# A change to a kernel

A Trainium2 kernel in raw Bass. Each change is traced through the code before it is run; then its result is given, and at the end why.

## The inputs

From the reference program:

~~~python
D_MODEL = 1024
BATCH = 1
SEQ = 1024
DEPTH = 1
DEC_BATCH = 8
DEC_SEQ = 1
PAST_LEN = 256
PAGE_SIZE = 128
HEAD_DIM = 64
DIL_PAIRS = ((128, 1), (512, 4), (2048, 16))
N_DIL = 3
H_G = D_MODEL // 256
N_A_HEADS = N_DIL * H_G
H_B = D_MODEL // 128
A_W = N_A_HEADS * HEAD_DIM
B_W = H_B * HEAD_DIM
N_IN = 3 * A_W + 3 * B_W + 2 * D_MODEL
BLK = 128
Q_BLK = 128
ALIBI_MAX = 8.0
SB_BIAS_INIT = -6.0
N_GROUPS = 4
E_PER = 8
N_EXPERTS = N_GROUPS * E_PER
TOP_K = 2
D_EXPERT = D_MODEL // 2
PLE_DIM = 256
EPS = 1e-6
kernel_name = 'dilated_stickbreak_hmoe_decoder_step'
_drawn_inputs = setup_inputs
def setup_inputs(seed: int = 0) -> dict:
    key = jax.random.key(seed)
    ks = iter(jax.random.split(key, 40))
    nrm = lambda shape, scale: jax.random.normal(next(ks), shape, jnp.float32) * scale
    gain = lambda shape: 1.0 + nrm(shape, 0.02)
    n_pages = PAST_LEN // PAGE_SIZE
    used = DEC_BATCH * n_pages
    n_pool = used + max(1, used // 4)
    page_table = jax.random.permutation(next(ks), n_pool)[:used].reshape(DEC_BATCH, n_pages).astype(jnp.int32)
    return {
        'x_prompt': nrm((BATCH, SEQ, D_MODEL), 1.0),
        'x_sample': nrm((DEC_BATCH, DEC_SEQ, D_MODEL), 1.0),
        'cache_win1': nrm((DEPTH, DEC_BATCH, min(DIL_PAIRS[0][0], PAST_LEN), 2, H_G, HEAD_DIM), 1.0),
        'cache_win2': nrm((DEPTH, DEC_BATCH, min(DIL_PAIRS[1][0], PAST_LEN), 2, H_G, HEAD_DIM), 1.0),
        'cache_win3': nrm((DEPTH, DEC_BATCH, min(DIL_PAIRS[2][0], PAST_LEN), 2, H_G, HEAD_DIM), 1.0),
        'cache_sb': nrm((DEPTH, n_pool, PAGE_SIZE, 2, H_B, HEAD_DIM), 1.0),
        'page_table': page_table,
        'p_prompt': nrm((DEPTH, BATCH, SEQ, PLE_DIM), 1.0),
        'p_sample': nrm((DEPTH, DEC_BATCH, DEC_SEQ, PLE_DIM), 1.0),
        'g_mix': gain((DEPTH, D_MODEL)),
        'w_in': nrm((DEPTH, D_MODEL, N_IN), D_MODEL ** -0.5),
        'w_oa': nrm((DEPTH, H_G * HEAD_DIM, D_MODEL), (H_G * HEAD_DIM) ** -0.5),
        'w_ob': nrm((DEPTH, B_W, D_MODEL), B_W ** -0.5),
        'b_sb': SB_BIAS_INIT + nrm((DEPTH, H_B), 0.5),
        'w_out': nrm((DEPTH, D_MODEL, D_MODEL), D_MODEL ** -0.5),
        'g_moe': gain((DEPTH, D_MODEL)),
        'w_rg': nrm((DEPTH, D_MODEL, N_GROUPS), D_MODEL ** -0.5),
        'b_rg': nrm((DEPTH, N_GROUPS), 0.01),
        'w_re': nrm((DEPTH, D_MODEL, N_GROUPS * E_PER), D_MODEL ** -0.5),
        'b_re': nrm((DEPTH, N_GROUPS * E_PER), 0.01),
        'w_up': nrm((DEPTH, N_EXPERTS, D_MODEL, D_EXPERT), D_MODEL ** -0.5),
        'w_gate': nrm((DEPTH, N_EXPERTS, D_MODEL, D_EXPERT), D_MODEL ** -0.5),
        'w_down': nrm((DEPTH, N_EXPERTS, D_EXPERT, D_MODEL), D_EXPERT ** -0.5),
        'g_ple': gain((DEPTH, D_MODEL)),
        'w_pg': nrm((DEPTH, D_MODEL, D_MODEL), D_MODEL ** -0.5),
        'w_pp': nrm((DEPTH, PLE_DIM, D_MODEL), PLE_DIM ** -0.5),
        'g_final': gain((D_MODEL,)),
    }
def setup_inputs(seed=0):
    import zlib
    import numpy as np
    out = dict(_drawn_inputs(seed))
    spreads = {}
    factors = {'g_mix': 2.838,
     'b_sb': 2.972,
     'b_rg': 24.183,
     'b_re': 13.815,
     'g_ple': 59.159,
     'g_final': 7.838,
     'cache_sb': 8.0,
     'g_moe': 3.97}
    for name, (base, spread) in spreads.items():
        noise = np.random.default_rng([zlib.crc32(name.encode()), seed]).standard_normal(out[name].shape)
        drawn = base * np.exp(spread * noise) if base else spread * noise
        out[name] = __import__('jax').numpy.asarray(drawn.astype(out[name].dtype))
    for name, factor in factors.items():
        out[name] = (out[name] * factor).astype(out[name].dtype)
    return out
~~~

## The kernel

This version passes the check below. Parts that the changes do not touch are left out, as marked.

~~~python
from contextlib import ExitStack
import concourse.bass as bass
from concourse import mybir
F32 = mybir.dt.float32
F32R = mybir.dt.float32r
I32 = mybir.dt.int32
ALU = mybir.AluOpType
ACT = mybir.ActivationFunctionType
AX = mybir.AxisListType.X
P = 128
D = 1024
KD = D // P
SEQ = 1024
DEC = 8
NT = SEQ + DEC
QT = SEQ // P
TT = QT + 1
HD = 64
N_DIL, H_G, H_B = 3, 4, 8
DIL = ((128, 1), (512, 4), (2048, 16))
A_W = N_DIL * H_G * HD
B_W = H_B * HD
QKV = 3 * A_W + 3 * B_W
N_IN = QKV + 2 * D
CHUNKS = QKV // P
CA, CB = A_W // P, B_W // P
# ... lines 27 to 41 left out
NB = MAXBLK + MAXBLK % 2
# ... lines 43 to 47 left out
SLOPES = [2.0 ** (-8.0 * (h + 1) / (N_DIL * H_G)) for h in range(N_DIL * H_G)]
def need(eng, sem, value):
    if not isinstance(value, int) or value > 0:
        eng.wait_ge(sem, value)
# ... lines 52 to 69 left out
class Ahead:
    def __init__(self, g, hold, sem):
        flat2 = g["u2"][:, :, :].rearrange("p t d -> p (t d)")
        u = g["u"][:, :, :].rearrange("p k n -> p (k n)")
        GW = H_G * HD
        HALF = 2 * DEC * GW
# ... lines 76 to 78 left out
        self.kq = hold("c_kq", [P, DEC, self.PG, B_W])
        flat = self.kq[:, :, :, :].rearrange("p b x n -> p (b x n)")
        by_token = lambda t: t.rearrange("p (x b n) -> p x b n", x=2, b=DEC)
# ... lines 82 to 87 stand in the diff
        self.ek_in = [sem(f"e_k_in{b}") for b in range(DEC)]
        self.gw_in = [sem(f"g_w_in{j}") for j in range(2)]
        self.pages = g["cache_sb"].rearrange("a n k c h d -> (a n) k c (h d)")
        self.tok = g["ztok"][SEQ:NT, :]
# ... lines 92 to 110 left out
def norm_and_project(nc, g, x_of):
    ctx = ExitStack()
    with ctx:
# ... lines 114 to 121 stand in the diff
        zd = flat2[0:DEC, TT * D - 2 * P:TT * D].rearrange("p (b n) -> p b n", b=2)
        turn_ps = [ctx.enter_context(nc.psum_tensor(f"p_turn{j}", [P, KD, P], F32)) for j in range(2)]
# ... lines 124 to 131 left out
        acc_full, zc_full, tail_full, tail_read, tp_full, zk_full, wh_full, wl_full, uh_full, ul_full = map(sem, (
# ... lines 133 to 146 left out
        uh, ul, ident, zT, ztok = g["uh"], g["ul"], g["ident"], g["zT"], g["ztok"]
        win_v = g["w_in"].rearrange("a (k p) n -> p (a k) n", p=P)
        zt_v = ztok[0:SEQ, :].rearrange("(t p) n -> p t n", p=P)
        block = ctx.enter_context(nc.Block())
        PASSES = CHUNKS // 2
        QUERIES = (CA + CB) // 2
        KEPT = PASSES - QUERIES
# ... lines 154 to 169 left out
        def final(it):
            return isinstance(it, int) and it == PASSES - 1
# ... lines 172 to 174 left out
        def _(sp):
# ... lines 176 to 190 left out
            def ahead(n):
# ... lines 192 to 205 left out
                if n == 3:
# ... lines 207 to 210 left out
                    for x in range(N_DIL):
                        a.query(sp, x, a.kq_in)
                        a.own_row(sp, a.Q, 0, x, a.kq_in)
# ... lines 214 to 219 stand in the diff
                pe.wait_ge(zc_full, it * 2 * NSPLIT + (b + 1) * NSPLIT)
                for n, (t0, m) in enumerate(GROUPS if kept else ()):
                    need(pe, zk_full, it * 4 + (2 * b + n - 1 - 4 * QUERIES))
# ... lines 223 to 225 left out
                need(pe, tail_read, it * 2 + (b - 1))
                if not (final(it) and b == 1):
                    pe.wait_ge(zc_full, it * 2 * NSPLIT + (b + 1) * NSPLIT + 1)
                pe.transpose(tail[b], zc[:, b, SEQ:NT], ident[:, :]).then_inc(tail_full, 1)
            def chunk_part(b, s, ks):
                t = slice(s * NS, (s + 1) * NS)
                for k in ks:
                    last = products(pe, acc[b * NSPLIT + s][:, 0:NS], wh[:, b, k, :], wl[:, b, k, :],
# ... lines 234 to 243 left out
            def first_chunks():
# ... lines 245 to 248 left out
                for n, (s, b, h) in enumerate(parts):
# ... lines 250 to 252 left out
                    if h == 0:
                        pe.wait_ge(wl_full, b + 1)
# ... lines 255 to 259 left out
            def step(it, shift, kept):
# ... lines 261 to 264 left out
                for b in range(2):
                    need(pe, zc_full, (it - 1) * 2 * NSPLIT + (b + 1) * NSPLIT)
                    need(pe, tail_read, it * 2 + (b - 2))
                    pe.wait_ge(wl_full, it * 2 + (b + 1))
# ... lines 269 to 277 left out
        def _(act):
            def cut(it, b):
                act.wait_ge(w_in[b], it * 16 + 16)
                if isinstance(it, int) and it == 1:
                    act.wait_ge(acc_full, 2 * NSPLIT - 1 + b)
                else:
                    need(act, acc_full, (it - 1) * 2 * NSPLIT + (b + 1) * NSPLIT)
                act.activation(wh[:, b, :, :], w[:, b, :, :], ACT.Copy).then_inc(wh_full, 1)
# ... lines 286 to 299 left out
            for t in range(TT):
# ... lines 301 to 305 left out
                act.activation(uh[:, :, t * P:t * P + r], turn_ps[t % 2][:, :, 0:r], ACT.Copy).then_inc(uh_full, 1)
                if t in (1, 2):
                    cut(0, t - 1)
            def step(it, shift, kept):
                for b in range(2):
                    need(act, tail_full, it * 2 + (b - 1))
                    need(act, z_out[b], it * 16)
                    for s in range(NSPLIT):
# ... lines 314 to 316 left out
                            act.wait_ge(acc_full, it * 2 * NSPLIT + (b * NSPLIT + s + 1))
                        act.activation(zc[:, b, s * NS:(s + 1) * NS], acc[b * NSPLIT + s][:, 0:NS],
# ... lines 319 to 324 stand in the diff
                                  zc[:, b, :]).then_inc(z_out[b], 16)
            each_pass(act, step)
            for b in range(2):
                act.wait_ge(z_out[b], PASSES * 16)
        @block.vector
        def _(dve):
            def cut(it, b):
                dve.wait_ge(wh_full, it * 2 + (b + 1))
                dve.tensor_tensor(wl[:, b, :, :], w[:, b, :, :], wh[:, b, :, :], ALU.subtract).then_inc(wl_full, 1)
# ... lines 334 to 349 left out
            def low(t):
                r, at = rows(t), slice(t * P, t * P + rows(t))
                dve.wait_ge(uh_full, t + 1)
                dve.tensor_tensor(ul[:, :, at], turn_ps[t % 2][:, :, 0:r], uh[:, :, at], ALU.subtract).then_inc(ul_full, 1)
# ... lines 354 to 357 left out
            for t in range(TT + 1):
# ... lines 359 to 369 left out
                if t in (2, 3):
                    cut(0, t - 2)
            def step(it, shift, kept):
# ... lines 373 to 378 stand in the diff
                        need(dve, k_out[b], it * 16)
                    for n, (t0, m) in enumerate(GROUPS if kept else ()):
                        dve.wait_ge(tp_full, it * 4 + (2 * b + n + 1 - 4 * QUERIES))
                        dve.tensor_copy(zk[:, b, t0:t0 + m, :], tp[n][:, :, :]).then_inc(zk_full, 1)
                    dve.wait_ge(tail_full, it * 2 + (b + 1))
                    dve.tensor_copy(zd[:, b, :], tail[b]).then_inc(tail_read, 1)
            each_pass(dve, step)
        @block.gpsimd
        def _(pool):
# ... lines 388 to 390 left out
                               base=0, pattern=[[-1, P]], channel_multiplier=1).then_inc(g["ident_set"], 1)
# ... lines 392 to 398 stand in the diff
                        pool.dma_start(zt_v[:, :, at], zk[:, b, :, :]).then_inc(k_out[b], 16)
                    pool.wait_ge(tail_read, it * 2 + (b + 1))
                    pool.dma_start(ztok[SEQ:NT, at], zd[:, b, :]).then_inc(k_out[b], 16)
# ... lines 402 to 406 left out
        p_, x = (it, j - lag) if j >= lag else (it - 1, j - lag + size)
# ... lines 408 to 419 left out
def window_rows(g):
    ztok = g["ztok"]
    GW = H_G * HD
# ... lines 423 to 431 left out
def stick_and_gates(nc, g, c0):
    ctx = ExitStack()
    with ctx:
        sb = lambda n, s, d=F32: ctx.enter_context(nc.sbuf_tensor(n, s, d))
        sem = lambda n: ctx.enter_context(nc.semaphore(n))
# ... lines 437 to 441 left out
        AB, KB, HALF = 7, 4, 512
# ... lines 443 to 446 left out
        CHUNK = M * NSPLIT
# ... lines 448 to 450 left out
        bias = (g["opening"]["bias"], sb("s_bias", [P, 2]))
# ... lines 452 to 457 left out
        gw = g["opening"]["gw"]
        gwh = sb("s_g_wh", [P, 2, KD, P], F32R)
        gwl = sb("s_g_wl", [P, 2, KD, P], F32R)
        gate = g["spare"]
        S = ps("s_S", [P, 2, HALF])
# ... lines 463 to 471 left out
        gw_in = g["opening"]["gw_in"]
        g_out = g["stick_out"]
        gwh_full, gwl_full, acc_full, gate_full = map(sem, ("s_wh_full", "s_wl_full", "s_acc_full", "s_gate_full"))
        ident, zT, ztok, obT, uh, ul, gT = (g[n] for n in ("ident", "zT", "ztok", "obT", "uh", "ul", "gT"))
# ... lines 476 to 508 left out
        ahead = CHUNK
# ... lines 510 to 518 left out
        def _(sp):
# ... lines 520 to 526 left out
            def load_gate(c):
                need(sp, gwl_full, c)
                sp.dma_start(gw[:, :, :], win_v[:, :, QKV + (c0 + c) * P:QKV + (c0 + c + 1) * P]).then_inc(gw_in, 16)
# ... lines 530 to 546 left out
        def _(pe):
# ... lines 548 to 579 left out
            def gates(m0, m1):
                for m in range(m0, m1):
# ... lines 582 to 587 left out
                    kk, part = divmod(x, 3)
# ... lines 589 to 606 left out
        def _(act):
            def cut(c):
                act.wait_ge(gw_in, 16 * (c + 1))
                need(act, acc_full, (c - 1) * NSPLIT)
                act.activation(gwh[:, c % 2, :, :], gw[:, :, :], ACT.Copy).then_inc(gwh_full, 1)
# ... lines 612 to 621 left out
            for s in range(LAST + 1):
# ... lines 623 to 630 left out
                if s < U and piece(s // 2, s % 2) > 0:
                    st, c = divmod(s, 2)
                    p_, n = st // QT, piece(st, c)
                    cols = slice(c * HALF, c * HALF + n)
                    if st % QT == 0 and c == 0:
                        act.wait_ge(minus_full, p_ + 1)
                    for b in range(2):
# ... lines 638 to 641 left out
                        act.activation(keep[:, u % KB, cols], S[:, b, 0:n], ACT.Sigmoid, scale=-SCALE,
                                       bias=minus[:, p_ % 2, b:b + 1]).then_inc(sig_full, 1)
                        if c == 0 and u >= AB:
                            act.wait_ge(tp_full, first[u - AB] + count[u - AB])
                        act.activation(take[:, u % AB, cols], S[:, b, 0:n], ACT.Sigmoid, scale=SCALE,
                                       bias=bias[p_ % 2][:, b:b + 1]).then_inc(sig_full, 1)
# ... lines 648 to 670 left out
        def _(dve):
            def cut(c):
                dve.wait_ge(gwh_full, c + 1)
                dve.tensor_tensor(gwl[:, c % 2, :, :], gw[:, :, :], gwh[:, c % 2, :, :],
                                  ALU.subtract).then_inc(gwl_full, 1)
# ... lines 676 to 679 left out
            for s in range(LAST + 1):
# ... lines 681 to 694 left out
                if live(s, TURN):
# ... lines 696 to 699 left out
                    dve.tensor_tensor(aT[:, u % 2, t0 * P:(t0 + m) * P], tp[(first[u] + count[u] - 1) % 2][:, 0:m * P],
                                      seen[:, HALF - m * P:HALF], ALU.mult).then_inc(edge_read, 1)
# ... lines 702 to 707 left out
def dilated(nc, g):
    ctx = ExitStack()
    with ctx:
        sb = lambda n, s, d=F32: ctx.enter_context(nc.sbuf_tensor("d_" + n, s, d))
        sem = lambda n: ctx.enter_context(nc.semaphore("d_" + n))
# ... lines 713 to 715 left out
        UNITS = 2 * QT
        TOTAL = PAIRS * UNITS
        HALF = SEQ // 2
        BAND = 2 * P
# ... lines 720 to 742 left out
        START = [sum(width(y) for y in range(u)) for u in range(UNITS + 1)]
# ... lines 744 to 768 left out
        v = sb("v", [P, N_DIL, QT, P])
        boh = sb("boh", [P, CB, NT], F32R)
        bol = sb("bol", [P, CB, NT], F32R)
        woh = sb("woh", [P, 2, CB, P], F32R)
        wol = sb("wol", [P, 2, CB, P], F32R)
        wo = g["m_w"]
        kept_y = g["spare"]
        row = sb("row", [P, 2, START[UNITS]])
        pT = sb("pT", [P, 2, 2, 512])
        bias = sb("bias", [P, H_G, N_DIL, BAND])
        acc = sb("acc", [P, PAIRS, SEQ])
        inv = sb("inv", [P, PAIRS, SEQ])
# ... lines 781 to 784 left out
        total = sb("total", [P, PAIRS, 2, QT])
        mrows = sb("mrows", [ROWS, PAIRS, 2, P])
# ... lines 787 to 794 stand in the diff
        yacc = ps("yacc", [P, 512])
        nat_ps = O[0:ROWS, P:2 * P]
# ... lines 797 to 799 left out
        drawn, kept, bias_step, bias_set = map(sem, ("drawn", "kept", "bias_step", "bias_set"))
# ... lines 801 to 804 left out
            "nat_full", "nat_kept", "far_full", "sum_full", "total_step", "inv_full", "inv_kept"))
        pT_full = [sem(f"pT_full{b}") for b in range(2)]
# ... lines 807 to 812 stand in the diff
        m_in = [[sem(f"m_in{p_}{n}") for n in range(2)] for p_ in range(PAIRS)]
        n_out = [[sem(f"n_out{p_}{n}") for n in range(2)] for p_ in range(PAIRS)]
        n_in = [[sem(f"n_in{p_}{n}") for n in range(2)] for p_ in range(PAIRS)]
        ident, zT, ztok, oaT, obT, ybT = g["ident"], g["zT"], g["ztok"], g["oaT"], g["obT"], g["ybT"]
# ... lines 817 to 825 left out
        def load_qk(eng, p_, x):
            c = x * PAIRS + p_
            eng.dma_start(q[:, x, :], zT[c, :, 0:SEQ]).then_inc(qk_in[p_][x], 16)
            eng.dma_start(k[:, x, :], zT[CA + c, :, 0:SEQ]).then_inc(qk_in[p_][x], 16)
        def load_v(eng, p_, xs):
            for x in xs:
                c = 2 * A_W + (x * PAIRS + p_) * P
                if x == 0:
                    eng.dma_start(v[:, x, :, :], ztok[0:SEQ, c:c + P].rearrange("(t p) n -> p t n", p=P))\
                        .then_inc(v_in[p_], 16)
                else:
                    for h in range(2):
                        eng.dma_start(v[:, x, h * STRIDE:(h + 1) * STRIDE, :],
                                      ztok[h * HALF:(h + 1) * HALF, c:c + P]
                                      .rearrange("(n r) c -> n r c", r=STRIDE)).then_inc(v_in[p_], 16)
        @block.sync
        def _(sp):
# ... lines 843 to 848 left out
            def classes_out(p_, src, at, dst, out_sem, in_sem):
                for b in range(2):
# ... lines 851 to 857 stand in the diff
                    natural_out(p_)
# ... lines 859 to 864 left out
                    sp.wait_ge(row_full, 2 * (p_ + 1) * UNITS)
# ... lines 866 to 869 left out
                    else:
                        sp.wait_ge(o_full, UNITS)
                        load_v(sp, 1, [1, 2])
                for p_ in range(PAIRS):
                    sp.wait_ge(p_full, 2 * (p_ + 1) * UNITS)
# ... lines 875 to 878 left out
                    for b in range(2):
                        sp.dma_start(inv[b * HD:(b + 1) * HD, p_, :],
                                     maxes[p_, 3, b, :].unsqueeze(0).broadcast_to([HD, SEQ])).then_inc(n_in[p_][1], 16)
        @block.gpsimd
        def _(pool):
            clear(pool, g["past_sems"])
            pool.iota(dist[:, :], pattern=[[-1, BAND]], base=P, channel_multiplier=1).then_inc(drawn, 1)
            pool.wait_ge(bias_step, 3)
            for x in range(N_DIL):
                pool.affine_select(out=md[:, x, :], in_=md[:, x, :], compare_op=ALU.is_ge, fill=NEG, base=P,
                                   pattern=[[-1, BAND]], channel_multiplier=1).then_inc(kept, 1)
            for x in range(2):
                pool.wait_ge(kept, x + 1)
                pool.affine_select(out=md[:, x, :], in_=md[:, x, :], compare_op=ALU.is_ge, fill=NEG,
                                   base=REACH[x] - P, pattern=[[1, BAND]], channel_multiplier=-1).then_inc(kept, 1)
# ... lines 894 to 905 stand in the diff
            def scores(a):
                p_, u = place(a)
# ... lines 908 to 914 stand in the diff
                        last = pe.matmul(S[a % 2][b][:, c:c + m * P], q[h, x, queries(u)], k[h, x, keys(u, x, m)],
# ... lines 916 to 919 left out
            def turn(a):
                p_, u = place(a)
                for b in range(2):
                    pe.wait_ge(p_full, 2 * a + b + 1)
                    need(pe, pT_full[b], a)
                    for t in range(width(u) // P):
                        c = START[u] + t * P
                        last = pe.transpose(tp[b][:, t * P:(t + 1) * P], row[:, b, c:c + P], ident[:, :])
# ... lines 928 to 962 left out
            def natural_rows(p_):
                pe.wait_ge(row_full, 2 * (p_ * UNITS + QT))
# ... lines 965 to 974 left out
            def other_part(s):
                for m in range(first_m[s], first_m[s] + plan[s]):
                    piece, x = divmod(m, M)
                    c, t = piece // NSPLIT, slice(piece % NSPLIT * NS, (piece % NSPLIT + 1) * NS)
                    kk, n = divmod(x, 3)
# ... lines 980 to 982 left out
                    if piece == 0 and n == 0:
                        pe.wait_ge(bol_full, kk + 1)
# ... lines 985 to 1010 left out
        def _(act):
# ... lines 1012 to 1014 left out
            def weight_high(c):
                act.wait_ge(wo_in[c % 2], 16 * (c // 2 + 1))
                need(act, yacc_full, (c - 1) * NSPLIT)
                act.activation(woh[:, c % 2, :, :], wo[:, c % 2, :, :], ACT.Copy).then_inc(woh_full, 1)
            def keep(piece):
# ... lines 1020 to 1022 left out
                act.activation(kept_y[:, c % 2, n * NS:(n + 1) * NS], yacc[:, 0:NS], ACT.Copy).then_inc(y_full, 1)
                if n == 0 and 1 <= c and c + 3 < KD:
                    load_weight(c + 3)
                if n == NSPLIT - 1:
                    if c + 2 < KD:
# ... lines 1028 to 1039 stand in the diff
                load_weight(c)
            for c in range(2):
                act.wait_ge(g["stick_out"][c], 16 * ((2 * KD - DECODE_GATES + 1 - c) // 2))
            for s in range(LAST):
                if s in evict_at:
                    keep(evict_at[s])
                if s in at_evict and place(at_evict[s])[1] < QT:
# ... lines 1047 to 1049 left out
                    act.activation(acc[:, p_, queries(u)], O[:, 0:P], ACT.Copy).then_inc(oa_read, 1)
                if s in at_turn:
# ... lines 1052 to 1055 left out
                    act.activation(pT[:, a % 2, 1, 0:n], tp[1][:, 0:n], ACT.Copy).then_inc(pT_full[1], 1)
                if s in at_exp:
# ... lines 1058 to 1060 left out
                    for b in range(2):
                        r = row[:, b, START[u]:START[u + 1]]
                        act.activation(r, r, ACT.Exp, scale=SCALE, bias=one(nm, p_, b, u),
# ... lines 1064 to 1067 left out
        def _(dve):
            dve.wait_ge(drawn, 1)
            for x in range(N_DIL):
                if x < 2:
                    dve.tensor_scalar(md[:, x, :], dist[:, :], -8.0 * DIL[x][1], None, ALU.mult).then_inc(bias_step, 1)
                else:
                    dve.tensor_scalar(rest[:, :], dist[:, :], OTHER - 1, None, ALU.bitwise_and).then_inc(bias_set, 1)
                    dve.wait_ge(bias_set, 1)
                    dve.tensor_scalar(off[:, x, :], rest[:, :], 0.0, NEG, ALU.is_gt, ALU.mult).then_inc(bias_set, 1)
                    dve.wait_ge(bias_set, 2)
# ... lines 1078 to 1089 stand in the diff
                    dve.wait_ge(row_full, 2 * (p_ + 1) * UNITS)
                    dve.tensor_tensor(oth[:, p_, 1, :, :], oth[:, p_, 1, :, :], mst[:, p_, 1, :, :],
# ... lines 1092 to 1109 left out
                if s in at_score:
                    a = at_score[s]
                    p_, u = place(a)
                    for b in range(2):
                        dve.wait_ge(s_full, 2 * a + b + 1)
                        if p_:
                            dve.wait_ge(tp_full, 2 * (a - UNITS) + b + 1)
# ... lines 1117 to 1141 left out
                if s in at_done:
# ... lines 1143 to 1145 left out
                    dve.tensor_tensor(oaT[:, p_, 0:SEQ], acc[:, p_, :], inv[:, p_, :], ALU.mult).then_inc(fin, 1)
def decode_and_gates(nc, g, chunks):
    ctx = ExitStack()
    with ctx:
        sb = lambda n, s, d=F32: ctx.enter_context(nc.sbuf_tensor(n, s, d))
        sem = lambda n: ctx.enter_context(nc.semaphore(n))
        ps = lambda n, s: ctx.enter_context(nc.psum_tensor(n, s, F32))
        GW = H_G * HD
        BHD, BHS = DEC * H_G, DEC * H_B
# ... lines 1155 to 1157 left out
        M = KD * 3
        GROUPS = chunks * NSPLIT
# ... lines 1160 to 1166 stand in the diff
        a = g["ahead"]
        K, Q, V, PK, PV, gw = a.K, a.Q, a.V, a.PK, a.kq, a.gw
        BANK = 512
        d_mask = flat2[:, CB * NT:CB * NT + BANK]
        d_own = flat2[:, CB * NT + BANK:CB * NT + 2 * BANK]
        s_own = [flat2[:, 0:BANK], flat2[:, BANK:2 * BANK]]
# ... lines 1173 to 1180 stand in the diff
        dist = small[:, 256:259]
        sl = small[:, 260:260 + 2 * H_G].rearrange("p (x h) -> p x h", x=2)
        bias = small[:, 268:268 + 2 * H_G].rearrange("p (x h) -> p x h", x=2)
# ... lines 1184 to 1201 left out
        pool_step, bias_set, dve_step, scored, s_full, sT_full, row_full, p_full, pn_full, \
            pT_full, pT_read, oT_full, done, d_masks, s_masks, o_full, d_own_full, s_own_full = map(sem, (
# ... lines 1204 to 1211 left out
        kq_in, v_in, ek_in, gw_in = a.kq_in, a.v_in, a.ek_in, a.gw_in
        g_out = g["decode_out"]
        gwh_full, gwl_full, acc_full, gate_full = map(sem, ("g_wh_full", "g_wl_full", "g_acc_full", "g_gate_full"))
        ident, ztok, oaT, obT, uh, ul, gT = (g[n] for n in ("ident", "ztok", "oaT", "obT", "uh", "ul", "gT"))
# ... lines 1216 to 1218 left out
        def _(sp):
            for x in range(N_DIL):
                a.own_row(sp, K, A_W, x, kq_in)
            for x in range(N_DIL):
# ... lines 1223 to 1225 left out
                a.load_page(sp, PV, b, 1, ev_in)
            o = g["opening"]
# ... lines 1228 to 1233 stand in the diff
            sp.dma_start(o["gw"][:, :, :], win_v[:, :, QKV + chunks * P:QKV + (chunks + 1) * P]).then_inc(o["gw_in"], 16)
            sp.dma_start(o["v"][:, :, :], ztok[0:SEQ, :].rearrange("(t p) n -> p t n", p=P)
                         [:, :, 3 * A_W + 2 * B_W:3 * A_W + 2 * B_W + P]).then_inc(o["qkv_in"][0], 16)
        @block.gpsimd
        def _(pool):
# ... lines 1239 to 1284 left out
            pool.memset(mx[:, :], 0.0).then_inc(bias_set, 1)
# ... lines 1286 to 1294 left out
        def _(dve):
            steps = [0]
            def then(ins):
                steps[0] += 1
# ... lines 1299 to 1305 stand in the diff
                if x == 0:
                    dve.wait_ge(kq_in, 12 * 16)
# ... lines 1308 to 1311 left out
                if x == 0:
                    dve.wait_ge(bias_set, 1)
                sv = s[:, x, :].rearrange("p (b h) -> p b h", h=H_G)
                dve.scalar_tensor_tensor(out=sv, in0=sv, scalar=SCALE,
                                         in1=bias[:, x, :].unsqueeze(1).to_broadcast([P, DEC, H_G]),
                                         op0=ALU.mult, op1=ALU.subtract).then_inc(s_full, 1)
# ... lines 1318 to 1334 left out
            def outputs(dst, src, full):
                dve.wait_ge(full, 1)
                dve.tensor_copy(dst, src).then_inc(done, 1)
# ... lines 1338 to 1347 left out
            def stick_chain():
                dve.wait_ge(z_full, 1)
                dve.tensor_scalar(ew.bitcast(I32), z.bitcast(I32), 0x7FFFFFFF, None, ALU.bitwise_and)\
                    .then_inc(w_full, 1)
                then(dve.tensor_scalar(er, z, 0.0, None, ALU.max))
# ... lines 1353 to 1359 stand in the diff
                if n == 0:
                    dilated_scores(0)
# ... lines 1362 to 1369 left out
                if n == D_VALUES + 2:
                    outputs(oaT[:, :, SEQ:NT], oT_ps, oT_full)
# ... lines 1372 to 1380 left out
                if n == S_VALUES + 2:
                    outputs(obT[:, :, SEQ:NT], eoT_ps, eoT_full)
        @block.scalar
        def _(act):
            def load_gate(c):
                act.dma_start(gw[c % 2], win_v[:, :, QKV + c * P:QKV + (c + 1) * P]).then_inc(gw_in[c % 2], 16)
            def cut(c):
                act.wait_ge(gw_in[c % 2], 16 * (c // 2 + 1))
# ... lines 1389 to 1401 stand in the diff
                act.activation(gate[:, c % 2, x * NS:(x + 1) * NS], acc[grp % 3][:, 0:NS], ACT.Copy).then_inc(gate_full, 1)
# ... lines 1403 to 1409 stand in the diff
            for b in range(DEC):
                act.dma_start(e_bias[b * H_B:(b + 1) * H_B, :], g["b_sb"].rearrange("a (h x) -> (a h) x", x=1))\
                    .then_inc(ebias_in, 16)
            for n in range(STEPS):
                if n in cut_at:
                    cut(cut_at[n])
                if n == D_SCORES_T:
                    act.wait_ge(row_full, 1)
                    act.activation(st[:, :, :], st[:, :, :], ACT.Exp, bias=mx[:, 1:2], accum_out=mx[:, 2:3])\
                        .then_inc(p_full, 1)
                if n == S_SCORES_T:
                    act.wait_ge(esT_full, 1)
                    act.wait_ge(ebias_in, 16 * DEC)
                    act.activation(z, es_ps.rearrange("p a b -> p (a b)"), ACT.Identity, scale=SCALE,
                                   bias=e_bias[:, :]).then_inc(z_full, 1)
# ... lines 1425 to 1427 left out
                    act.activation(ew, ew, ACT.Ln, bias=1.0).then_inc(t_full, 1)
# ... lines 1429 to 1433 left out
        def _(pe):
# ... lines 1435 to 1441 stand in the diff
                                    ul[:, kk, t], kk == 0, kk == KD - 1)
                    if kk == KD - 1:
                        last.then_inc(acc_full, 1)
                    if between and kk in (KD // 4 - 1, KD - 1):
                        between(kk // 4)
# ... lines 1447 to 1512 left out
def merge_and_residual(nc, g, x_of, p_all, p_last):
    ctx = ExitStack()
    with ctx:
        sb = lambda n, s, d=F32: ctx.enter_context(nc.sbuf_tensor(n, s, d))
        sem = lambda n: ctx.enter_context(nc.semaphore(n))
# ... lines 1518 to 1534 left out
        wh, wl = (sb(n, [P, KD, D], F32R) for n in ("r_wh", "r_wl"))
# ... lines 1536 to 1576 left out
        wh_full, wl_full, small_in, acc_full, h_full, ssq, mean, root, inv, u2_full, tp_full, u2T_full, lg_full, lg_read, cleared = \
# ... lines 1578 to 1646 left out
        def _(pe):
            def group(j):
# ... lines 1649 to 1653 left out
                for i in range(q):
                    cols = slice((c + i) * P, (c + i + 1) * P)
# ... lines 1656 to 1689 left out
            for t in range(TT):
# ... lines 1691 to 1693 left out
                for k in range(KD):
# ... lines 1695 to 1698 left out
                    for c in range(2):
                        cols = slice(c * 512, (c + 1) * 512)
# ... lines 1701 to 1925 left out
def route(nc, g):
    ctx = ExitStack()
    with ctx:
        sb = lambda n, s, d=F32: ctx.enter_context(nc.sbuf_tensor("t_" + n, s, d))
        sem = lambda n: ctx.enter_context(nc.semaphore("t_" + n))
# ... lines 1931 to 1949 left out
        inv, second, token, pad, row = (sb(n, [P, NB]) for n in ("inv", "second", "token", "pad", "row"))
# ... lines 1951 to 2021 left out
        def _(pe):
            def product(t):
# ... lines 2024 to 2026 left out
                for c in range(2):
                    cols = slice(c * 512, (c + 1) * 512)
# ... lines 2029 to 2145 left out
def experts_and_finish(nc, g, y_of):
    ctx = ExitStack()
    with ctx:
        sb = lambda n, s, d=F32: ctx.enter_context(nc.sbuf_tensor("x_" + n, s, d))
        sem = lambda n: ctx.enter_context(nc.semaphore("x_" + n))
# ... lines 2151 to 2181 left out
        C = D // 2
# ... lines 2183 to 2229 left out
        def _(sp):
# ... lines 2231 to 2248 left out
            def last_rows(np_):
# ... lines 2250 to 2299 left out
        def _(pe):
# ... lines 2301 to 2328 left out
            def down(n, b, it):
                pe.wait_ge(hl_full, n + 1)
                need(pe, y_read, n * 2)
                for k in range(KF):
                    pe.wait_ge(dl_full, n * KF + (k + 1))
                    for c in range(2):
                        cols = slice(c * 512, (c + 1) * 512)
# ... lines 2336 to 2366 left out
            def decode_half(c):
                cols = slice(c * C, (c + 1) * C)
# ... lines 2369 to 2377 left out
            def gated_half(v, c):
                r = rows(at(v))
                cols = slice(c * C, (c + 1) * C)
# ... lines 2381 to 2521 left out
        def _(dve):
# ... lines 2523 to 2615 left out
            def last_gated(v):
# ... lines 2617 to 2619 left out
                for c in range(2):
                    cols = slice(c * C, (c + 1) * C)
# ... lines 2622 to 2705 left out
def build(nc, g):
    ctx = ExitStack()
    with ctx:
        def dram(n, s, d=F32):
            return nc.dram_tensor(n, s, d, kind="Internal").ap()
        def sb(n, s, d=F32):
            return ctx.enter_context(nc.sbuf_tensor(n, s, d))
        weights = ExitStack()
        def held(n, s, d=F32):
            return weights.enter_context(nc.sbuf_tensor(n, s, d))
        g = dict(g)
        g["zT"] = dram("zT", (CHUNKS, P, NT))
        g["ztok"] = dram("ztok", (NT, QKV))
        g["gT"] = nc.dram_tensor("gT", (2 * KD, P, NT), F32, kind="Internal").ap()
# ... lines 2720 to 2724 left out
        g["maxes"] = dram("maxes", (H_G // 2, 4, 2, SEQ))
        g["meta"] = nc.dram_tensor("meta", (P, 4), I32, kind="Internal").ap()
        g["ident"] = sb("ident", [P, P])
# ... lines 2728 to 2733 stand in the diff
            g[n] = [ctx.enter_context(nc.semaphore(f"{n}{j}")) for j in range(2)]
        g["kept"] = ctx.enter_context(nc.semaphore("kept"))
# ... lines 2736 to 2745 left out
        uh = nc.sbuf_tensor("uh", [P, KD, NT], F32R, side="right")
        g["uh"] = uh.__enter__()
        ul = nc.sbuf_tensor("ul", [P, KD, NT], F32R, side="right")
        g["ul"] = ul.__enter__()
        with nc.sbuf_tensor("u2", [P, TT, D], F32) as u2:
# ... lines 2751 to 2757 left out
            ahead_sem = lambda n: ctx.enter_context(nc.semaphore(n))
            with nc.sbuf_tensor("s_bias0", [P, 2], F32) as bias0, nc.sbuf_tensor("u", [P, KD, NT], F32) as g["u"]:
                g["ahead"] = Ahead(g, lambda n, s, d=F32: opened.enter_context(nc.sbuf_tensor(n, s, d)), ahead_sem)
# ... lines 2761 to 2766 left out
                                "gw": by_tile(part[3], KD), "q1": part[4], "k1": part[5], "v1": by_tile(part[6], QT), "r0": part[7], **opening}
# ... lines 2768 to 2777 left out
            g["t_const_set"] = ctx.enter_context(nc.semaphore("t_const"))
# ... lines 2779 to 2797 left out
            g["x_x_in"], g["pp_out"], g["x_y_out"] = ([ctx.enter_context(nc.semaphore(f"{n}{b}")) for b in range(2)] for n in ("x_x_in", "pp_out", "x_y_out"))
            for n in ("wg_in", "wu_in"):
                g["x_" + n] = [ctx.enter_context(nc.semaphore(f"x_{n}{j}")) for j in range(2)]
            for n in ("gh_full", "uh_full", "gl_full", "ul_full", "x_clear", "idx_full", "gather_due"):
                g["x_" + n] = ctx.enter_context(nc.semaphore("x_" + n))
# ... lines 2803 to 2827 left out
    for n, shape in _OUT:
# ... lines 2829 to 2833 left out
~~~

## The check

Each version is built for the chip and then run in the instruction-level simulator with its race detector on. The run must end, and the outputs must be finite and agree with the reference within bounds. A version can fail by a data race, a semaphore race, a deadlock, NaN or inf, wrong values, a read of memory that it has not written, or a refusal by the build. The simulator fills memory that was never written with NaN and refuses most reads of bytes that still belong to an earlier tile.

## Change 1, to the kernel above

~~~diff
--- before.py
+++ after.py
@@ -82,6 +82,7 @@
         self.K, self.Q, self.V = by_token(flat[:, 0:HALF]), by_token(flat[:, HALF:2 * HALF]), by_token(flat2[:, 0:HALF])
         self.PK = u[:, 0:DEC * self.PG * B_W].rearrange("p (b x n) -> p b x n", b=DEC, x=self.PG)
         self.table = hold("e_table", [1, DEC * self.PG], I32)
+        self.wh, self.wl = (hold(n, [P, 2, KD, P], F32R) for n in ("p_wh", "p_wl"))
         self.gw = [hold("g_w", [P, KD, P])[:, :, :],
                    flat2[:, (CB + 1) * NT:(CB + 1) * NT + KD * P].rearrange("p (k n) -> p k n", k=KD)]
         self.kq_in, self.v_in, self.table_in = sem("c_kq_in"), sem("c_v_in"), sem("e_table_in")
@@ -114,8 +115,7 @@
         sb = lambda n, s, d=F32: ctx.enter_context(nc.sbuf_tensor(n, s, d))
         sem = lambda n: ctx.enter_context(nc.semaphore(n))
         w = sb("p_w", [P, 2, KD, P])
-        wh = sb("p_wh", [P, 2, KD, P], F32R)
-        wl = sb("p_wl", [P, 2, KD, P], F32R)
+        wh, wl = g["ahead"].wh, g["ahead"].wl
         zc = sb("p_zc", [P, 2, NT])
         flat2 = g["u2"][:, :, :].rearrange("p t d -> p (t d)")
         zk = flat2[:, (CB + 2) * NT:(CB + 2) * NT + 2 * QT * P].rearrange("p (b t n) -> p b t n", b=2, t=QT)
@@ -214,6 +214,12 @@
             each_pass(sp, step, ahead)
             for c in range(2):
                 sp.dma_start(a.gw[c], win_v[:, :, QKV + c * P:QKV + (c + 1) * P]).then_inc(a.gw_in[c], 16)
+            for b in range(2):
+                cols = slice((CHUNKS - 2 + b) * P, (CHUNKS - 1 + b) * P)
+                sp.wait_ge(zk_full, 4 * (KEPT - 1) + 2 * (b + 1))
+                sp.dma_start(zt_v[:, :, cols], zk[:, b, :, :]).then_inc(g["last_rows"], 16)
+                sp.wait_ge(tail_read, 2 * (PASSES - 1) + b + 1)
+                sp.dma_start(ztok[SEQ:NT, cols], zd[:, b, :]).then_inc(g["last_rows"], 16)
         @block.tensor
         def _(pe):
             def turn(it, b, kept):
@@ -319,6 +325,9 @@
                                        ACT.Copy).then_inc(zc_full, 1)
                     if not final(it):
                         cut(it + 1, b)
+                    elif b == 0:
+                        act.wait_ge(a.gw_in[0], 16)
+                        act.activation(wh[:, 0, :, :], a.gw[0], ACT.Copy).then_inc(wh_full, 1)
                 for b in range(2):
                     act.wait_ge(zc_full, it * 2 * NSPLIT + (b + 1) * NSPLIT)
                     act.dma_start(zT[bass.ds(it * 2 + (b + shift), 1), :, :].rearrange("a p n -> (a p) n"),
@@ -373,6 +382,9 @@
                 for b in range(2):
                     if not final(it):
                         cut(it + 1, b)
+                    elif b == 0:
+                        dve.wait_ge(wh_full, 2 * PASSES + 1)
+                        dve.tensor_tensor(wl[:, 0, :, :], a.gw[0], wh[:, 0, :, :], ALU.subtract).then_inc(wl_full, 1)
                     if kept:
                         dve.wait_ge(k_out[b], it * 32 - QUERIES * 16)
                     else:
@@ -392,7 +404,7 @@
             for t in (a.K, a.Q, a.V):
                 pool.memset(t[:, 1, :, :], 0.0).then_inc(cleared, 1)
             def step(it, shift, kept):
-                for b in range(2):
+                for b in () if final(it) else range(2):
                     at = bass.ds((it * 2 + (b + shift)) * P, P)
                     if kept:
                         pool.wait_ge(zk_full, it * 4 + (2 * (b + 1) - 4 * QUERIES))
@@ -787,8 +799,8 @@
         drows = sb("drows", [ROWS, PAIRS, 2, P])
         dist = row[:, 0, 0:BAND].bitcast(I32)
         rest = row[:, 0, BAND:2 * BAND].bitcast(I32)
-        off = row[:, 1, 0:N_DIL * BAND].rearrange("p (x n) -> p x n", x=N_DIL)
-        md = row[:, 1, N_DIL * BAND:2 * N_DIL * BAND].rearrange("p (x n) -> p x n", x=N_DIL)
+        off, md = (row[:, 1, START[UNITS] - n * N_DIL * BAND:START[UNITS] - (n - 1) * N_DIL * BAND]
+                   .rearrange("p (x n) -> p x n", x=N_DIL) for n in (2, 1))
         S = [[ps(f"S{n}{b}", [P, 512]) for b in range(2)] for n in range(2)]
         tp = [ps(f"tp{b}", [P, 512]) for b in range(2)]
         O = ps("O", [P, 512])
@@ -807,6 +819,7 @@
         wo_in, y_out = ([sem(f"{n}{b}") for b in range(2)] for n in ("wo_in", "y_out"))
         boh_full, bol_full, woh_full, wol_full, yacc_full, y_full = map(sem, (
             "boh_full", "bol_full", "woh_full", "wol_full", "yacc_full", "y_full"))
+        first_in = sem("first_in")
         qk_in = [[sem(f"qk_in{p_}{x}") for x in range(N_DIL)] for p_ in range(PAIRS)]
         v_in = [sem(f"v_in{p_}") for p_ in range(PAIRS)]
         m_out = [[sem(f"m_out{p_}{n}") for n in range(2)] for p_ in range(PAIRS)]
@@ -851,7 +864,10 @@
                     sp.dma_start(classes(p_, at)[:, b, :, :], by_class(src, p_)[:, b, :, :]).then_inc(out_sem, 16)
                 sp.wait_ge(out_sem, 32)
                 sp.dma_start(dst, natural(p_, at)).then_inc(in_sem, 16)
-            for x in range(N_DIL):
+            for cols, done in ((slice(0, HALF), first_in), (slice(HALF, SEQ), qk_in[0][0])):
+                sp.dma_start(q[:, 0, cols], zT[0, :, cols]).then_inc(done, 16)
+                sp.dma_start(k[:, 0, cols], zT[CA, :, cols]).then_inc(done, 16)
+            for x in range(1, N_DIL):
                 load_qk(sp, 0, x)
             with nc.allow_non_contiguous_dma(reason="maxima and sums in another order"):
                 for p_ in range(PAIRS):
@@ -894,12 +910,10 @@
             def weight_low(c):
                 pool.wait_ge(woh_full, c + 1)
                 pool.tensor_tensor(wol[:, c % 2, :, :], wo[:, c % 2, :, :], woh[:, c % 2, :, :], ALU.subtract).then_inc(wol_full, 1)
-            for c in range(2):
-                weight_low(c)
             for kk in range(CB):
                 pool.wait_ge(boh_full, kk + 1)
                 pool.tensor_tensor(bol[:, kk, :], obT[:, kk, :], boh[:, kk, :], ALU.subtract).then_inc(bol_full, 1)
-            for c in range(2, KD):
+            for c in range(KD):
                 weight_low(c)
         @block.tensor
         def _(pe):
@@ -908,7 +922,9 @@
                 need(pe, row_full, 2 * (a - 1))
                 c = 0
                 for x, m in parts(u):
-                    if u in (0, QT):
+                    if a == 0:
+                        pe.wait_ge(first_in, 32)
+                    elif u in (QT // 2 if p_ == 0 else 0, QT):
                         pe.wait_ge(qk_in[p_][x], 32)
                     for b in range(2):
                         h = slice(b * HD, (b + 1) * HD)
@@ -1028,12 +1044,13 @@
                         weight_high(c + 2)
                     act.wait_ge(y_full, piece + 1)
                     act.dma_start(ybT[c, :, :], kept_y[:, c % 2, :]).then_inc(y_out[c % 2], 16)
+            for kk in range(CB):
+                act.activation(boh[:, kk, :], obT[:, kk, :], ACT.Copy).then_inc(boh_full, 1)
+            act.wait_ge(qk_in[0][0], 32)
             for c in range(2):
                 load_weight(c)
             act.wait_ge(qk_in[0][1], 32)
             load_v(act, 0, range(N_DIL))
-            for kk in range(CB):
-                act.activation(boh[:, kk, :], obT[:, kk, :], ACT.Copy).then_inc(boh_full, 1)
             for c in range(2):
                 weight_high(c)
             for c in range(2, 4):
@@ -1078,12 +1095,20 @@
                     dve.scalar_tensor_tensor(out=md[:, x, :], in0=dist[:, :], scalar=-8.0 * STRIDE, in1=off[:, x, :],
                                              op0=ALU.mult, op1=ALU.add).then_inc(bias_step, 1)
             dve.wait_ge(kept, 5)
-            for h in range(H_G):
-                for x in range(N_DIL):
-                    dve.tensor_scalar(bias[:, h, x, :], md[:, x, :], SLOPES[x * H_G + h], None, ALU.mult)\
-                        .then_inc(bias_set, 1)
-            dve.wait_ge(bias_set, 2 + H_G * N_DIL)
+            def sloped(heads, sets):
+                for h in heads:
+                    for x in sets:
+                        dve.tensor_scalar(bias[:, h, x, :], md[:, x, :], SLOPES[x * H_G + h], None, ALU.mult)\
+                            .then_inc(bias_set, 1)
+            sloped((0, 1), (0,))
+            dve.wait_ge(bias_set, 2 + 2)
             for s in range(LAST):
+                if s == 2:
+                    sloped((0, 1), (1, 2))
+                if s == 4:
+                    sloped((2, 3), range(N_DIL))
+                if s == QT:
+                    dve.wait_ge(bias_set, 2 + H_G * N_DIL)
                 if s in at_joint:
                     p_ = at_joint[s]
                     dve.wait_ge(m_in[p_][0], 32)
@@ -1160,7 +1185,7 @@
         D_SCORES_T, D_PROBS_T, D_VALUES = 4, 5, 6
         S_SCORES_T, S_WEIGHTS_T, S_VALUES = 10, 11, 13
         STEPS = GROUPS + 2
-        ROWS_OUT = 16 * (2 * (CHUNKS // 2) - (CA + CB) // 2)
+        ROWS_OUT = 16 * (2 * (CHUNKS // 2 - 1) - (CA + CB) // 2)
         S_SCORES = {4: (0, 2), 5: (2, 4), 6: (4, 6), 7: (6, 8)}
         cut_at = {max(0, (c - 1) * NSPLIT): c for c in range(1, chunks)}
         flat2 = g["u2"][:, :, :].rearrange("p t d -> p (t d)")
@@ -1173,8 +1198,7 @@
         s_mask = flat2[:, NT + DEC:NT + DEC + BANK]
         wide = sb("e_wide", [P, DEC, B_W])
         Qs = wide
-        gwh = sb("g_wh", [P, 2, KD, P], F32R)
-        gwl = sb("g_wl", [P, 2, KD, P], F32R)
+        gwh, gwl = a.wh, a.wl
         gate = g["spare"]
         small = g["spare_small"]
         st = small[0:BHD, 0:2 * P].rearrange("p (x n) -> p x n", x=2)
@@ -1228,6 +1252,7 @@
             sp.wait_ge(es_full, DEC * PG)
             for b in range(2):
                 sp.wait_ge(g["pool_dma"][b], ROWS_OUT)
+            sp.wait_ge(g["last_rows"], 64)
             sp.dma_start(o["q"][:, :], g["zT"][3 * CA, :, 0:SEQ]).then_inc(o["qkv_in"][0], 16)
             sp.dma_start(o["k"][:, :], g["zT"][3 * CA + CB, :, 0:SEQ]).then_inc(o["qkv_in"][0], 16)
             sp.dma_start(o["bias"][:, :], g["b_sb"][:, 0:2].broadcast_to([P, 2])).then_inc(o["qkv_in"][0], 16)
@@ -1299,7 +1324,7 @@
                 ins.then_inc(dve_step, 1)
                 dve.wait_ge(dve_step, steps[0])
             def cut(c):
-                dve.wait_ge(gwh_full, c + 1)
+                dve.wait_ge(gwh_full, c)
                 dve.tensor_tensor(gwl[:, c % 2, :, :], gw[c % 2], gwh[:, c % 2, :, :],
                                   ALU.subtract).then_inc(gwl_full, 1)
             def dilated_scores(x):
@@ -1353,7 +1378,6 @@
                 dve.wait_ge(t_full, 2)
                 then(dve.tensor_tensor_scan(cum[:, ::-1], ew[:, ::-1], er[:, ::-1], 0.0, ALU.add, ALU.add))
                 dve.tensor_tensor(z, z, cum, ALU.subtract).then_inc(al_full, 1)
-            cut(0)
             for n in range(STEPS):
                 if n in cut_at:
                     cut(cut_at[n])
@@ -1389,13 +1413,14 @@
                 need(act, acc_full, (c - 1) * NSPLIT)
                 act.activation(gwh[:, c % 2, :, :], gw[c % 2], ACT.Copy).then_inc(gwh_full, 1)
                 if c + 2 < chunks:
-                    act.wait_ge(gwl_full, c + 1)
+                    act.wait_ge(gwl_full, c)
                     load_gate(c + 2)
             def evict(grp):
                 c, x = divmod(grp, NSPLIT)
                 if grp == 0:
                     for b in range(2):
                         act.wait_ge(g["pool_dma"][b], ROWS_OUT)
+                    act.wait_ge(g["last_rows"], 64)
                 if x == 0:
                     need(act, g_out[c % 2], 16 * (c // 2))
                 act.wait_ge(acc_full, grp + 1)
@@ -1403,7 +1428,7 @@
                 if x == NSPLIT - 1:
                     act.wait_ge(gate_full, grp + 1)
                     act.dma_start(gT[c, :, :], gate[:, c % 2, :]).then_inc(g_out[c % 2], 16)
-            cut(0)
+            load_gate(2)
             act.dma_start(Qs[:, :, :], ztok[SEQ:NT, 3 * A_W:3 * A_W + B_W].unsqueeze(0)
                           .broadcast_to([P, DEC, B_W])).then_inc(eq_in, 16)
             act.preload_act_table_set("natural_log_exp_and_others")
@@ -1435,7 +1460,7 @@
             def gates(grp, between):
                 c, x = divmod(grp, NSPLIT)
                 t = slice(x * NS, (x + 1) * NS)
-                pe.wait_ge(gwl_full, c + 1)
+                need(pe, gwl_full, c)
                 need(pe, gate_full, grp - 2)
                 for kk in range(KD):
                     last = products(pe, acc[grp % 3][:, 0:NS], gwh[:, c % 2, kk, :], gwl[:, c % 2, kk, :], uh[:, kk, t],
@@ -2728,6 +2753,7 @@
         g["ident_set"] = ctx.enter_context(nc.semaphore("ident_set"))
         g["pool_dma"] = [ctx.enter_context(nc.semaphore("pool_dma_" + n)) for n in (
             "ztok_out0", "ztok_out1", "rows_moved", "y_out0", "y_out1", "y_in0", "y_in1")]
+        g["last_rows"] = ctx.enter_context(nc.semaphore("ztok_last"))
         opening = {"qkv_in": [ctx.enter_context(nc.semaphore(f"s_qkv_in{j}")) for j in range(2)],
                    "gw_in": ctx.enter_context(nc.semaphore("s_g_w_in"))}
         for n in ("decode_out", "stick_out"):
~~~

### Trace

1. Hunks in order.
- Ahead: `self.wh, self.wl` become held F32R tiles, [P,2,KD,P].
- Norm: `wh, wl` alias them. SP takes the last pass's four ztok stores, on `g["last_rows"]`. ACT and DVE split gate chunk 0 into slot 0 in the final pass. Pool skips that pass.
- Dilated: `off, md` move to the end of `row[:, 1]`. q/k of set 0 load in halves on `first_in` and `qk_in[0][0]`. Pool does `bol` before `wol`. PE waits, the ACT prologue and the DVE slope products are reordered.
- Decode: `ROWS_OUT` shrinks, `last_rows` waits are added, `gwh, gwl = a.wh, a.wl`, `cut(0)` goes, counts drop by one, `load_gate(2)` is issued directly.
- Build: semaphore `ztok_last`.

2. Space. Each held tile is 2·8·128·4 = 8192 bytes per partition, 16 KiB for both. Norm loses its own p_wh/p_wl and decode its g_wh/g_wl, the same 16 KiB each. The close of `opened` is left out, so later phases cannot be added up.

3. Final-pass split on ACT. CHUNKS = 3840/128 = 30, PASSES = 15, so final is it = 14. Is PE still reading `wh[:, 0]` when ACT overwrites it? For b = 0 ACT has run its evictions, each behind `act.wait_ge(acc_full, it * 2 * NSPLIT + (b * NSPLIT + s + 1))`, so every product of slot 0 has finished. DVE's earlier subtract from that slot finished before PE passed `wl_full`. The source `a.gw[0]` is loaded behind `act.wait_ge(a.gw_in[0], 16)`. The slot is free and its source is present.

4. The split on DVE. `wh_full` had reached 2·15 = 30; ACT's extra increment gives 31 = `2 * PASSES + 1`. PE's reads of `wl[:, 0]` finished through acc_full, then ACT, then wh_full. An F32 minus F32R subtract into F32R has the operand types of the existing `cut`.

5. Can this deadlock? SP issues both gate loads after `each_pass(sp, ...)` and before its new waits, so ACT's wait needs no later work. DVE stalls in b = 0 until ACT has evicted b = 0; those products need weights cut one pass earlier. PE's final turn for b = 0 waits for one eviction of b = 1; ACT reaches it after its split, needing `tail_full` 28. PE's `zk_full` wait for b = 1, n = 0 is 36+1, met by DVE after its subtract. No cycle shows.

6. Last stores. SP waits zk_full 4·9+2(b+1) = 38 and 40, where Pool waited 14·4+2(b+1)-20: equal. `tail_read` 29 and 30 match too. Columns are chunks 28 and 29; Pool's expression gives these when the last shift is 0. That line is left out, but 30 chunks in 15 passes leave 28 as the largest start. `for b in () if final(it) else range(2)` parses as a conditional iterable. Five query passes with one DMA and nine kept with two give 23·16; `ROWS_OUT` = 16·(28-5) = 23·16. DVE's final `k_out` wait, 14·32-80 = 368, is also 23·16. `last_rows` gets 4·16 = 64.

7. Who uses zk afterwards? zk occupies flat2 6192..8240 and zd 8960..9216, clear of gw[1] at 5160..6184. `gate` is `g["spare"]`, whose address is left out; ACT's first eviction into it now waits ROWS_OUT and `last_rows` 64. SP waits for both before reading the opening chunks of zT and ztok. Decode's printed early ztok reads are query or dilated columns. All but the last pass's stores had landed when DVE passed `k_out` 368, so those reads need no `last_rows`.

8. Decode counts. Gate 0 needs no `gwl_full` wait because slot 0 was written in the previous block. `need(pe, gwl_full, 0)` emits nothing. Chunk 1 makes gwh_full 1 and gwl_full 1, matching `c`. Chunk 2 needs `acc_full` 3, which frees slot 0, and gw_in[0] at 32: 16 earlier plus `load_gate(2)`.
The load overwrites gw[0], read by the DVE subtract; the handover rests on the block boundary, across which phases already hand tiles such as uh and ul with no wait. S_VALUES+2 = 15 lies within STEPS only if chunks exceeds 4, so chunk 2 exists.

9. Dilated loads. `first_in` gets 32 from columns 0..511 of q and k, `qk_in[0][0]` 32 from the rest. PE waits first_in at a = 0. Units 1 to 3 touch blocks 0 to 3, inside 512 columns. Unit 4 reads block 4 and waits `qk_in[0][0]` because QT//2 = 4. Unit 8 waits for its sets; pair 1 waits at u = 0. Each half comes before its use, provided `parts(u)` below QT holds set 0 only, which fits ACT's separate eviction for those units; its definition is left out. Whether SP's local name `done` hides another is in left-out lines.

10. Moved scratch. Could scores overwrite md before the slope products read it? md is the last 768 columns of row[:, 1], off the 768 before. With set-0 units at most 256 wide, units 0..7 end by about 1920. The other eight, at two 128-column sets or more, add at least 2048, so md starts at 3200 or later and off at 2432 or later. Products issue before the loop and at s = 2 and 4, and `dve.wait_ge(bias_set, 2 + H_G * N_DIL)` at s = 8 completes them (14 increments) before unit 8. The first wait, 4, equals 2 plus the two set-0 products for heads 0 and 1. Heads 2 and 3 serve pair 1, from a = 16. `dist` in row[:, 0] was last read before `kept` 5.

11. Pool and ACT order. ACT makes boh first from obT, an earlier phase's result; Pool's bol needs only boh_full. ACT then loads weights and makes woh, and Pool follows with wol. ACT's possible wait on wol is met, since Pool's four bol steps depend on nothing later. `act.wait_ge(qk_in[0][0], 32)` depends on unconditional SP loads.

12. Weighing. No printed line gives a fault. The riskiest new access is the overwrite of `wh[:, 0]` in the final pass, closed by ACT's acc_full waits; next is the reuse of zk's bytes, guarded by `last_rows` 64. Left-out readers of ztok's last columns are the remaining doubt. The forecast is that the version will pass.

Verdict before the run: it passes the check (chance of passing: 82 in 100).

### Result

The version passed the check. It also gave the right result on a Trainium2 chip.

## Why change 1 passed

A near version failed with a data race:

~~~text
RaceCondition: Single-core race (core 0)
READ(d_row) without proper synchronization with prior op WRITE(d_row) which is DVE instruction #421, but this READ is only synchronized with DVE instructions through #410.
Prior Instruction I-8952 : DVE TENSOR_TENSOR_REDUCE_ADD_MAX wait:S[d_s_full]>=8 out=[dt.float32@d_row_set+5632:[[9984, 128], [1, 256]], dt.float32@d_mst_set+11:[[64, 128], [1, 1]]] in=[dt.float32@d_bias_set+768:[[3072, 128], [1, 256]], dt.float32@d_S11_set:[[512, 128], [1, 256]], -1000000000000000000000000000000, 1] isa_opcode=174 verify=True op_name=TENSOR_TENSOR_REDUCE_ADD_MAX rd1_en=True subdim=0 shape=CustomDveShape.TTSS imm2=0.0 row=1 perf_max=0 stateful=False 
[cut]
~~~

From that version to this one:

~~~diff
--- before.py
+++ after.py
@@ -800,6 +800,6 @@
         dist = row[:, 0, 0:BAND].bitcast(I32)
         rest = row[:, 0, BAND:2 * BAND].bitcast(I32)
-        off = row[:, 1, 0:N_DIL * BAND].rearrange("p (x n) -> p x n", x=N_DIL)
-        md = row[:, 1, N_DIL * BAND:2 * N_DIL * BAND].rearrange("p (x n) -> p x n", x=N_DIL)
+        off, md = (row[:, 1, START[UNITS] - n * N_DIL * BAND:START[UNITS] - (n - 1) * N_DIL * BAND]
+                   .rearrange("p (x n) -> p x n", x=N_DIL) for n in (2, 1))
         S = [[ps(f"S{n}{b}", [P, 512]) for b in range(2)] for n in range(2)]
         tp = [ps(f"tp{b}", [P, 512]) for b in range(2)]
~~~

The change splits the slope products: only `sloped((0, 1), (0,))` runs before the step loop, while `sloped((0, 1), (1, 2))` and `sloped((2, 3), range(N_DIL))` run at s = 2 and s = 4. The masks `md` and `off` are scratch inside `row`, which the early score steps are already filling. So `md` must lie where no score lands before its last read.

In the near version `off` took columns 0 to 767 of `row[:, 1]` and `md` 768 to 1535. Its message shows a DVE score writing `d_row_set+5632`, 256 columns wide. The row stride 9984 is two halves of 4992, so 5632 is column 640 of the second half: 640 to 895, overlapping `md`'s first 128 columns. A READ of `d_row` was synchronized with DVE only through #410, not with #421. The reader is cut from the message; since the two versions differ only in where `off` and `md` lie, and `off` is read only before the loop, it is a late slope product reading `md`.

With START[UNITS] = 4992, the new slice `START[UNITS] - n * N_DIL * BAND` puts `off` at 3456 to 4223 and `md` at 4224 to 4991. Only late units write there, and `dve.wait_ge(bias_set, 2 + H_G * N_DIL)` at s == QT orders all products first. The message reports a read that follows a write on the same engine with no wait between them; a wait there would not mend the near version, because the score has by then replaced part of `md`.

The trace in hindsight. The forecast was right. Step 10 decided it: it asked whether scores could overwrite `md` before the slope products read it, and closed this with the new position and the wait at s = 8. Its bounds, "md starts at 3200 or later and off at 2432 or later", hold: the stride 9984 gives 4224 and 3456. Its counts recount: 2 + 2 = 4 and 2 + 12 = 14. The unit widths and the score schedule were in left-out lines; the message's stride supports the total, and the pass settles the doubt for the simulator. Steps 6, 7 and 9 also rested partly on left-out lines (the last shift, the place of `spare`, `parts(u)`); the run found no race there.

To carry over. When scratch aliased inside a larger buffer gets its reads deferred into the loop that fills that buffer, compute which columns each early step writes, and find the wait that orders the last deferred read before the first overlapping write, even on one engine.
